# A change to a kernel

A Trainium2 kernel in raw Bass. Each change is traced through the code before it is run; then its result is given, and at the end why.

## The inputs

From the reference program:

~~~python
D_MODEL = 1024
BATCH = 1
SEQ = 1024
DEPTH = 1
DEC_BATCH = 8
DEC_SEQ = 8
PAST_LEN = 4096
PAGE_SIZE = 128
N_HEADS = 8
KV_HEADS = 2
HPG = N_HEADS // KV_HEADS
HEAD_DIM = 64
ATT_W = N_HEADS * HEAD_DIM
KV_W = KV_HEADS * HEAD_DIM
N_BRANCH = 3
L_CMP = 32
L_SEL = 64
CMP_PER_SEL = L_SEL // L_CMP
N_SEL = 16
N_FORCED = 3
N_TOP = N_SEL - N_FORCED
WINDOW = 512
Q_BLK = 128
SCALE = HEAD_DIM ** -0.5
ROT_DIM = HEAD_DIM // 4
ROPE_THETA = 500000.0
POOL_WINDOWS = (2, 4, 8, 16)
POOL_GROUPS = len(POOL_WINDOWS)
POOL_W = D_MODEL - ATT_W
POOL_GC = POOL_W // POOL_GROUPS
POOL_HIST = max(POOL_WINDOWS) - 1
MIX_W = ATT_W + POOL_W
OFF_KVC = ATT_W
OFF_KVS = OFF_KVC + 2 * KV_W
OFF_KVW = OFF_KVS + 2 * KV_W
OFF_GATE = OFF_KVW + 2 * KV_W
OFF_POOL = OFF_GATE + N_HEADS * N_BRANCH
IN_W = OFF_POOL + POOL_W
D_FF = -(-8 * D_MODEL // (3 * 256)) * 256
EPS = 1e-6
NEG = -1e30
kernel_name = 'nsa_pool_parallel_hybrid_step'
_drawn_inputs = setup_inputs
def setup_inputs(seed: int = 0) -> dict:
    key = jax.random.key(seed)
    ks = jax.random.split(key, 24)
    n_pages = PAST_LEN // PAGE_SIZE
    n_pool = (5 * DEC_BATCH * n_pages + 3) // 4
    win_buf = min(WINDOW, PAST_LEN)
    nrm = jax.random.normal
    f32 = jnp.float32
    page_table = jax.random.permutation(ks[7], n_pool)[:DEC_BATCH * n_pages]
    page_table = page_table.reshape(DEC_BATCH, n_pages).astype(jnp.int32)
    return {
        'x_prompt': nrm(ks[0], (BATCH, SEQ, D_MODEL), f32),
        'x_sample': nrm(ks[1], (DEC_BATCH, DEC_SEQ, D_MODEL), f32),
        'cache_kv_cmp': nrm(ks[2], (DEPTH, n_pool, PAGE_SIZE, 2, KV_HEADS, HEAD_DIM), f32),
        'cache_kv_sel': nrm(ks[3], (DEPTH, n_pool, PAGE_SIZE, 2, KV_HEADS, HEAD_DIM), f32),
        'cache_kv_win': nrm(ks[4], (DEPTH, DEC_BATCH, win_buf, 2, KV_HEADS, HEAD_DIM), f32),
        'state_pool': nrm(ks[5], (DEPTH, DEC_BATCH, POOL_HIST, POOL_W), f32),
        'page_table': page_table,
        'g_pre_mix': 1.0 + 0.1 * nrm(ks[8], (DEPTH, D_MODEL), f32),
        'g_post_mix': 1.0 + 0.1 * nrm(ks[9], (DEPTH, D_MODEL), f32),
        'g_pre_ffn': 1.0 + 0.1 * nrm(ks[10], (DEPTH, D_MODEL), f32),
        'g_post_ffn': 1.0 + 0.1 * nrm(ks[11], (DEPTH, D_MODEL), f32),
        'w_in': nrm(ks[12], (DEPTH, D_MODEL, IN_W), f32) * D_MODEL ** -0.5,
        'cmp_pos': (1.0 + 0.1 * nrm(ks[13], (DEPTH, L_CMP, 2, HEAD_DIM), f32)) / L_CMP,
        'w_cmp': nrm(ks[14], (DEPTH, 2, HEAD_DIM, HEAD_DIM), f32) * HEAD_DIM ** -0.5,
        'w_pool': nrm(ks[15], (DEPTH, POOL_GROUPS, POOL_GC, POOL_GC), f32) * POOL_GC ** -0.5,
        'pool_scale': 1.0 + 0.1 * nrm(ks[16], (DEPTH, POOL_W), f32),
        'w_out': nrm(ks[17], (DEPTH, MIX_W, D_MODEL), f32) * MIX_W ** -0.5,
        'w_gate': nrm(ks[18], (DEPTH, D_MODEL, D_FF), f32) * D_MODEL ** -0.5,
        'w_up': nrm(ks[19], (DEPTH, D_MODEL, D_FF), f32) * D_MODEL ** -0.5,
        'w_down': nrm(ks[20], (DEPTH, D_FF, D_MODEL), f32) * D_FF ** -0.5,
    }
def setup_inputs(seed=0):
    import zlib
    import numpy as np
    out = dict(_drawn_inputs(seed))
    spreads = {}
    factors = {'cmp_pos': 7.414}
    for name, (base, spread) in spreads.items():
        noise = np.random.default_rng([zlib.crc32(name.encode()), seed]).standard_normal(out[name].shape)
        drawn = base * np.exp(spread * noise) if base else spread * noise
        out[name] = __import__('jax').numpy.asarray(drawn.astype(out[name].dtype))
    for name, factor in factors.items():
        out[name] = (out[name] * factor).astype(out[name].dtype)
    return out
~~~

## The kernel

This version passes the check below. Parts that the changes do not touch are left out, as marked.

~~~python
from contextlib import ExitStack
import concourse.bass as bass
from concourse import mybir
F32 = mybir.dt.float32
F16 = mybir.dt.float16
I32 = mybir.dt.int32
U32 = mybir.dt.uint32
ALU = mybir.AluOpType
ACT = mybir.ActivationFunctionType
AX = mybir.AxisListType.X
P = 128
D = 1024
KD = D // P
SEQ = 1024
NT = SEQ // P
SB, ST = 8, 8
NS = SB * ST
TOK = SEQ + NS
TILES = NT + 1
PAST = 4096
# ... lines 21 to 23 left out
H, G, HPG, HD = 8, 2, 4, 64
ATT = H * HD
KV = G * HD
KVR = 2 * KV
LC, LS = 32, 64
WIN = 512
# ... lines 30 to 36 left out
ZKV = 3 * KVR + NGATE
# ... lines 38 to 40 left out
NEG = -1e30
SCALE = HD ** -0.5
WS = 32.0
ROT = 16
# ... lines 45 to 47 left out
RAW = 4
CONST = {}
_n = 0
# ... lines 51 to 57 stand in the diff
NEARLY = CONST["win_mask"][0]
def constants():
    import numpy as np
    c = np.zeros((P, NCONST), np.float32)
    def put(name, a):
        o, w = CONST[name]
        a = np.asarray(a, np.float32)
        c[:a.shape[0], o:o + w] = a.reshape(a.shape[0], w)
# ... lines 66 to 83 left out
    rg, rj, rt = r // 32, r // 8 % 4, r % 8
# ... lines 85 to 88 left out
    put("head_mask", np.repeat((rg * 4 + rj)[:, None] == np.arange(H)[None, :], 3, axis=1))
    put("cmp_off", (p % 4)[:, None] * NCH + np.arange(NCH)[None, :])
# ... lines 91 to 101 stand in the diff
    def __init__(self, eng, sem):
        self.eng, self.sem, self.base, self.n = eng, sem, 0, 0
    def __call__(self, ins):
        ins.then_inc(self.sem, 1)
        self.n += 1
        self.eng.wait_ge(self.sem, self.base + self.n)
    def loop(self, count, per):
        start = self.base + self.n
        return start, start + count * per
    def at(self, base):
        self.base, self.n = base, 0
def program(nc, a, out):
    ctx = ExitStack()
    with ctx:
        sem_names = {}
        def sem(name):
            if name not in sem_names:
                sem_names[name] = ctx.enter_context(nc.semaphore(name))
            return sem_names[name]
        arena = ctx.enter_context(nc.sbuf_tensor("arena", [P, 52400], F32))
        psum = ctx.enter_context(nc.psum_tensor("psum", [P, 8, 512], F32))
# ... lines 123 to 146 left out
        z_all = keep(TILES, ZKV)
# ... lines 148 to 153 left out
        after_tokens = keep.at
# ... lines 155 to 171 left out
        assert tokens_at + IN_SLOTS * INW <= summ_at
        raw_in = [arena[:, tokens_at + k * INW:tokens_at + (k + 1) * INW] for k in range(IN_SLOTS)]
# ... lines 174 to 192 stand in the diff
        hist = rs(PW)
        prod_p = rs(NT, KVR)
# ... lines 195 to 218 left out
        neg_m = rp(4)
        row_sum = rp(4)
# ... lines 221 to 249 stand in the diff
        ident = const("ident")
        rope_tab = const("rope").rearrange("p (t r) -> p t r", t=TILES)
# ... lines 252 to 267 left out
        pe_due = sem("pe_due")
# ... lines 269 to 273 left out
        def bank(b):
            return psum[:, b, :]
# ... lines 276 to 390 left out
        def setup_dve(dve, step, rotate):
# ... lines 392 to 482 left out
            step(nc.vector.memset(sel_mask, 0.0))
# ... lines 484 to 489 stand in the diff
            step(nc.vector.reciprocal(cmp_sum, cmp_sum))
# ... lines 491 to 496 left out
            for i in range(NT):
                dve.wait_ge(pc_applied, i + 1)
                for g in range(G):
                    c = i * H + g * HPG
                    ins = nc.vector.tensor_tensor(mixT[:, 0:HPG, i * P + g * HD:i * P + (g + 1) * HD],
                                                  bank(i)[:, g * 256:(g + 1) * 256].rearrange("p (j d) -> p j d", j=HPG),
                                                  cmp_sum[:, c:c + HPG].unsqueeze(2).broadcast_to([P, HPG, HD]), ALU.mult)
# ... lines 504 to 511 stand in the diff
            pool.wait_ge(setup_pe_done, 3)
            fix = const("pool_fix").rearrange("p (k h) -> p k h", k=4)
            for k in range(4):
                src = uT[:, k, :]
                for n in range(k + 1):
                    d = 1 << n
                    dst = pool_a[n % 2]
                    step(nc.gpsimd.tensor_tensor(dst[:, 2 * d - 1:PCOL], src[:, 2 * d - 1:PCOL], src[:, d - 1:PCOL - d], ALU.add))
                    src = dst
# ... lines 521 to 524 left out
        y_done, y_saved = sem("y_done"), sem("y_saved")
# ... lines 526 to 544 left out
        s_done, m_ready, p_ready, t_done, pv_done, o_used, q_ready = (sem(n) for n in (
            "s_done", "m_ready", "p_ready", "t_done", "pv_done", "o_used", "q_ready"))
        pT_saved = [sem(f"pT_saved{x}") for x in range(2)]
        NPASS = 0
# ... lines 549 to 592 left out
        def every_pass(eng, step_of, chain=None):
# ... lines 594 to 625 left out
            def turn(qt, j, p, n):
                x = p % 2
                y, half, _ = qt.group(j, p, n)
                if n == 0:
                    pe.wait_ge(p_ready, qt.count(j, p) + 3)
                pe.wait_ge(pT_saved[y], half + 1)
                for m, block in enumerate(qt.groups[p][n]):
                    ins = pe.transpose(bank(4 + y)[:, m * P:(m + 1) * P], probs[x][:, block[4]:block[4] + P], ident)
                ins.then_inc(t_done, 1)
# ... lines 635 to 700 left out
            def soften(qt, j, p, turned):
                x = p % 2
                if turned is not None:
                    act.wait_ge(t_done, turned)
                act.wait_ge(m_ready, qt.count(j, p) + 1)
                for u, (kind, g) in enumerate(qt.passes[p]):
                    n = qt.keys[kind][1] * P
                    S = psum[:, 2 * x:2 * x + 2, :].rearrange("p a n -> p (a n)")[:, u * 512:u * 512 + n]
                    ins = nc.scalar.activation(probs[x][:, u * 512:u * 512 + n], S, ACT.Exp, bias=neg_m[:, 2 * x + u:2 * x + u + 1],
                                               accum_out=row_sum[:, 2 * x + u:2 * x + u + 1])
                ins.then_inc(p_ready, 1)
# ... lines 712 to 728 left out
        def prompt_dve(dve, step):
# ... lines 730 to 747 left out
            def weights(qt, j, p):
# ... lines 749 to 757 left out
            def mix(qt, j, p):
                x = p % 2
                dve.wait_ge(pv_done, qt.count(j, p) + 1)
                dve.wait_ge(o_used, qt.count(j, p) + 2)
                for u, (_, g) in enumerate(qt.passes[p]):
                    head = mixT[:, bass.ds(j, 1), qt.i * P + g * HD:qt.i * P + (g + 1) * HD].rearrange("p a d -> p (a d)")
                    ins = nc.vector.scalar_tensor_tensor(head, bank(6 + x)[:, u * HD:(u + 1) * HD], coef[:, 2 * x + u:2 * x + u + 1],
                                                         head, ALU.mult, ALU.add)
                ins.then_inc(o_used, 1)
# ... lines 767 to 782 left out
            first = q_tiles[0]
# ... lines 784 to 786 left out
            every_pass(dve, step_of, step)
# ... lines 788 to 1027 stand in the diff
        h2T = parts(rf(KD * TOK), KD)
        fT = arena[:, h2T_at:h2T_at + KD * TOK].rearrange("p (k n) -> p k n", k=KD)
# ... lines 1030 to 1035 left out
        rt = Region(after_tokens + KD * TOK)
        w_out = parts(rt(KD * D), KD)
# ... lines 1038 to 1062 left out
        mix_ready, o_done, o_std, x1_done, x1_std, xn_ready, h2_turned, h2_ready = (sem(n) for n in (
# ... lines 1064 to 1066 left out
        act_mixed, act_high = sem("act_mixed"), sem("act_high")
        gu_loaded, gu_done, silu_done, act_ready = sem("gu_loaded"), sem("gu_done"), sem("silu_done"), sem("act_ready")
        down_loaded, down_done, down_saved = sem("down_loaded"), sem("down_done"), sem("down_saved")
# ... lines 1070 to 1142 left out
        def ffn_pe(pe):
# ... lines 1144 to 1156 left out
            def turn(t, s):
                n = rows_of(t)
                pe.wait_ge(xn_ready, t + 1)
                if isinstance(t, int) and t:
                    pe.wait_ge(h2_read, t)
                for k in range(KD):
                    ins = pe.transpose(bank(4 + k // 4)[:, k % 4 * P:k % 4 * P + n], xn[s][0:n, k * P:(k + 1) * P], ident[0:n, 0:n])
                ins.then_inc(h2_turned, 1)
# ... lines 1165 to 1193 left out
            with pe.Fori(0, KD // 2) as m:
                for s in range(2):
                    pe.wait_ge(down_split, m * 2 + s + 1)
                    for c, (c0, c1) in enumerate(TC):
                        pe.wait_ge(down_saved, m * 6 + (3 * s + c + 1))
                        product(bank(3 * s + c), d_parts[s], actT, FT, c0, c1).then_inc(down_done, 1)
# ... lines 1200 to 1213 left out
            turn_back(NT, 0)
        def ffn_act(act):
# ... lines 1216 to 1223 stand in the diff
            def rms(src, s, n, junk, col, done, step, eps="eps"):
                step(nc.scalar.activation(junk, src, ACT.Square, accum_out=col(0)))
                nc.scalar.activation(col(1), col(0), ACT.Sqrt, scale=1.0 / D, bias=const(eps)[0:n]).then_inc(done, 1)
            step = Chain(act, sem("act_norm_step"))
            def norms(t, s):
                n = rows_of(t)
                act.wait_ge(o_done, t + 3)
# ... lines 1231 to 1234 left out
            def high(t, s):
                n = rows_of(t)
                act.wait_ge(h2_read, t + 1)
                nc.scalar.activation(h2T[0][:, :, bass.ds(t * P, n)], h2_f[s][:, :, 0:n], ACT.Copy).then_inc(h2_high, 1)
# ... lines 1239 to 1245 left out
            start, end = step.loop(7, 2)
# ... lines 1247 to 1260 left out
            def gate(f, s):
                for c, (c0, c1) in enumerate(TC):
                    act.wait_ge(gu_done, f * 3 + (c + 1))
                    act.wait_ge(act_ready, f * 3 + (c + 1))
                    nc.scalar.activation(silu_out[c][:, 0:c1 - c0], bank(2 * c)[:, 0:c1 - c0], ACT.Silu, scale=1.0 / WS).then_inc(silu_done, 1)
                    act.wait_ge(act_mixed, f * 3 + (c + 4))
                    nc.scalar.activation(actT[0][:, bass.ds(f, 1), c0:c1].rearrange("p a n -> p (a n)"),
                                         silu_out[c][:, 0:c1 - c0], ACT.Copy).then_inc(act_high, 1)
# ... lines 1269 to 1281 left out
            def down(k, s):
                for c, (c0, c1) in enumerate(TC):
                    act.wait_ge(down_done, k * 3 + (c + 1))
                    nc.scalar.activation(fT[:, bass.ds(k, 1), c0:c1].rearrange("p a n -> p (a n)"),
                                         bank(3 * s + c)[:, 0:c1 - c0], ACT.Copy, scale=1.0 / WS).then_inc(down_saved, 1)
# ... lines 1287 to 1298 left out
            start, end = step.loop(NT, 1)
# ... lines 1300 to 1304 left out
            norm_f(NT, 0)
        def ffn_dve(dve, step):
# ... lines 1307 to 1313 stand in the diff
            def wide(s, n):
                return psum[0:n, 2 * s:2 * s + 2, :].rearrange("p a n -> p (a n)")
            def x1_of(t, n):
                return x1[0:n, t, :] if isinstance(t, int) else x1[0:n, bass.ds(t, 1), :].rearrange("p a d -> p (a d)")
            def residual(t, s, loads):
# ... lines 1319 to 1324 left out
                nc.vector.tensor_tensor(x1_of(t, n), x1_of(t, n), x_res[s][0:n, :], ALU.add).then_inc(x1_done, 1)
            def normed(t, s):
# ... lines 1327 to 1330 left out
                nc.vector.tensor_scalar(xn[s][0:n, :], x1_of(t, n), c(3), None, ALU.mult).then_inc(xn_ready, 1)
# ... lines 1332 to 1389 left out
            def finish(t, s, stores):
# ... lines 1391 to 1396 left out
                nc.vector.tensor_tensor(y_slot[s][0:n, :], y_slot[s][0:n, :], x1_of(t, n), ALU.add).then_inc(y_ready, 1)
            start, end = step.loop(NT, 2)
# ... lines 1399 to 1403 left out
            finish(NT, 0, 16 * (NT // 2 + 1))
        block = ctx.enter_context(nc.Block())
# ... lines 1406 to 1413 stand in the diff
            ptab = a["page_table"].rearrange("b j -> j b")
# ... lines 1415 to 1421 left out
            sp.dma_start(cmp_pos, a["cmp_pos"].rearrange("o l c d -> o (l c) d").broadcast_to([P, 2 * LC, HD])).then_inc(misc_loaded, 16)
# ... lines 1423 to 1429 left out
            sp.dma_start(win_out[:, 0:WIN - ST, :], new_win[:, ST:WIN, :]).then_inc(stored, 16)
            pool_out = out["pool_sample"].rearrange("l b h c -> (l b) h c")
            pool_in = a["state_pool"].rearrange("l b h c -> (l b) h c")
            sp.dma_start(pool_out[:, 0:HIST - ST, :], pool_in[:, ST:HIST, :]).then_inc(stored, 16)
# ... lines 1434 to 1449 left out
            for name, c0 in (("kv_cmp", 0), ("kv_sel", KVR)):
                dst = out[name + "_prompt"].rearrange("l b (t p) k g d -> p (l b t) (k g d)", p=P)
                sp.dma_start(dst, z_all[:, 0:NT, c0:c0 + KVR]).then_inc(stored, 16)
                dst = out[name + "_sample"].rearrange("l b t k g d -> (l b t) (k g d)")
# ... lines 1454 to 1646 left out
            def turn(t, s):
                pe.wait_ge(x_scaled, t + 1)
                for k in range(KD):
                    ins = pe.transpose(xT_ps[:, k, :], x_slot[s][:, k * P:(k + 1) * P], ident)
                ins.then_inc(xT_done, 1)
# ... lines 1652 to 1716 left out
~~~

## The check

Each version is built for the chip and then run in the instruction-level simulator with its race detector on. The run must end, and the outputs must be finite and agree with the reference within bounds. A version can fail by a data race, a semaphore race, a deadlock, NaN or inf, wrong values, a read of memory that it has not written, or a refusal by the build. The simulator fills memory that was never written with NaN and refuses most reads of bytes that still belong to an earlier tile.

## Change 1, to the kernel above

~~~diff
--- before.py
+++ after.py
@@ -51,7 +51,7 @@
 for _name, _w in (("ident", 128), ("rope", TILES * 2 * ROT), ("rope_cmp", 2 * ROT), ("causal", 128),
                   ("far", 128), ("cmp_mask", NT * NC_P), ("place", 60), ("jsum", 64), ("pool_fix", 4 * HIST),
                   ("head_mask", NGATE), ("cmp_off", NCH), ("sel_off", 2), ("eps", 1), ("eps_ws", 1),
-                  ("win_mask", WIN), ("new_mask", SB * NS), ("gate_pick", SB * NS)):
+                  ("win_mask", WIN // 2), ("new_mask", SB * NS), ("gate_pick", SB * NS)):
     CONST[_name] = (_n, _w)
     _n += _w
 NCONST = _n
@@ -91,11 +91,13 @@
     put("sel_off", (p % 4)[:, None] * 2 + np.arange(2)[None, :])
     put("eps", np.full((P, 1), EPS))
     put("eps_ws", np.full((P, 1), EPS * WS * WS))
-    tok = (np.arange(P)[None, :] * 4 + np.arange(4)[:, None]).reshape(-1)
-    put("win_mask", np.where(tok[None, :] > rt[:, None], 0.0, NEG))
+    row, half = p % NS, p // NS
+    rt2 = row % 8
+    tok = np.arange(P)[None, None, :] * 4 + 2 * half[:, None, None] + np.arange(2)[None, :, None]
+    put("win_mask", np.where(tok > rt2[:, None, None], 0.0, NEG))
     kb, kt = r // 8, r % 8
     b = np.arange(SB)
-    put("new_mask", np.where((kb[None, None, :] == b[None, :, None]) & (kt[None, None, :] <= rt[:, None, None]), 0.0, NEG))
+    put("new_mask", np.where((kb[None, None, :] == b[None, :, None]) & (kt[None, None, :] <= rt2[:, None, None]), 0.0, NEG))
     put("gate_pick", ((r // 8)[:, None, None] == b[None, :, None]) & ((r % 8)[:, None, None] == rt[None, None, :]))
     return c
 class Chain:
@@ -174,19 +176,21 @@
         r2 = Region(after_tokens)
         mixT = r2(KD, TOK)
         late = r2(NCONST - NEARLY)
+        scores_at = r2.at - CONST["gate_pick"][1]
         w_pool = r2(4, P)
         w_cmp = r2(2, P)
         ckT_p = r2(G, NC_P)
         cv_p = r2(KV)
         ckT_s = r2(SB, P)
+        assert scores_at + PAST // 2 + NS + WIN // 2 <= r2.at
         cv_s = r2(SB, KV)
         p_cmp = r2(SB, P)
         sel_mask = r2(SB, P)
         q_bd = r2(SB, NS)
         g_mix = r2(SB, 3)
-        v_new = r2(2, KV)
+        v_new = r2(2, KV + 1)
         kT_new = r2(2, NS)
-        raw_sel = [r2(LC, KVR), None]
+        raw_sel = [r2(LC, KVR)]
         work_at = r2.at
         rs = Region(work_at - LC * KVR)
         pos_rep = rs(2, HD)
@@ -221,29 +225,26 @@
         coef = rp(4)
         pool_a = [summ.rearrange("p b r -> p (b r)")[:, 0:PCOL], rp(PCOL)]
         rq = Region(tokens_at)
-        raw_sel[1] = rq(LC, KVR)
-        s_all = rq(PAST + 2 * NS + WIN)
-        kT_cur = [rq(4 * P) for _ in range(2)]
-        pT_s = [rq(8, NS) for _ in range(2)]
+        raw_sel += [rq(LC, KVR) for _ in range(2)]
+        S_W = PAST // 2 + NS + WIN // 2
+        s_all = [Region(scores_at)(S_W), rq(S_W)]
         raw_win = [rq(4, KVR) for _ in range(2)]
         assert rq.at <= after_tokens
-        rows_b = rq.at
-        assert rows_b + 3 * D <= after_tokens
         rq = Region(work_at)
-        q_s = [rq(NS) for _ in range(2)]
-        pc_s = [rq(P) for _ in range(2)]
-        c_max = rq(12)
+        kT_cur = [rq(4 * P) for _ in range(4)]
+        pT_s = [rq(4, P) for _ in range(3)]
+        c_max = rq(8)
+        top = rq(2)
+        top_other = rq(2)
         neg_s = rq(2)
-        sum_s = rq(6)
-        coef_s = rq(6)
+        coef_s = rq(4)
         o_s = rq(HD)
-        raw_out = [rq(KD - 3, D), arena[:, rows_b:rows_b + 3 * D].rearrange("p (k n) -> p k n", k=3)]
+        raw_out = raw_sel[2].rearrange("p c r -> p (c r)").rearrange("p (k n) -> p k n", k=KD)
         pt_i = ctx.enter_context(nc.sbuf_tensor("pt_i", [P, SB], I32))
         pt_f = ctx.enter_context(nc.sbuf_tensor("pt_f", [P, SB], F32))
         idx_f = ctx.enter_context(nc.sbuf_tensor("idx_f", [P, SB, NCH], F32))
         cmp_idx = ctx.enter_context(nc.sbuf_tensor("cmp_idx", [P, SB * NCH], I32))
         sel_idx = ctx.enter_context(nc.sbuf_tensor("sel_idx", [P, (SB + 1) * 2], I32))
-        sel_cur = [[ctx.enter_context(nc.sbuf_tensor(f"sel_cur{s}{h}", [P, 1], I32)) for h in range(2)] for s in range(2)]
         def const(name):
             o, w = CONST[name]
             return cst[:, o:o + w] if o < NEARLY else late[:, o - NEARLY:o - NEARLY + w]
@@ -484,6 +485,7 @@
             step(nc.vector.tensor_scalar(
                 sel_mask[0:NS, :, 2:P - 2].rearrange("p b (n c) -> p b n c", c=2),
                 cand[2][0:NS, :, 0:NCAND].unsqueeze(3).broadcast_to([NS, SB, NCAND, 2]), -0.5, NEG, ALU.is_ge, ALU.mult))
+            step(nc.vector.tensor_copy(sel_mask[NS:P], sel_mask[0:NS]))
             dve.wait_ge(pc_exp, 1)
             step(nc.vector.tensor_reduce(cmp_sum.rearrange("p (t h) -> p t h", t=NT), pc, AX, ALU.add))
             step(nc.vector.tensor_scalar(cmp_sum, cmp_sum, 1e-30, None, ALU.max))
@@ -504,8 +506,9 @@
             ins.then_inc(setup_dve_done, 1)
         def setup_pool(pool, step):
             projection_over(pool)
+            nc.gpsimd.memset(v_new[0:NS, :, 0:1], 1.0)
             for c, c0 in enumerate((KVR, 2 * KVR)):
-                nc.gpsimd.tensor_copy(v_new[0:NS, c, :], z_all[0:NS, NT, c0 + KV:c0 + 2 * KV])
+                nc.gpsimd.tensor_copy(v_new[0:NS, c, 1:KV + 1], z_all[0:NS, NT, c0 + KV:c0 + 2 * KV])
             nc.gpsimd.tensor_copy(kT_new[:, 0, :], ksT[:, SEQ:TOK])
             nc.gpsimd.tensor_copy(kT_new[:, 1, :], kwT[:, SEQ:TOK]).then_inc(new_saved, 1)
             pool.wait_ge(hist_in, 1)
@@ -788,240 +791,288 @@
             save_heads(dve, copy, 0)
         sel_rows = a["cache_kv_sel"].rearrange("l n (r c) k g d -> (l n r) (c k g d)", c=LC // 2)
         out_loaded = sem("out_loaded")
-        sel_loaded, win_loaded = [sem("sel_loaded0"), sem("sel_loaded1")], [sem("win_loaded0"), sem("win_loaded1")]
-        sel_cur_ready, sel_due, rows_ready = sem("sel_cur_ready"), sem("sel_due"), sem("rows_ready")
-        k_turned, kT_ready, chunk_done, chunk_saved = sem("k_turned"), sem("kT_ready"), sem("chunk_done"), sem("chunk_saved")
-        top_ready, w_ready, pt_done, sample_pv, sample_mixed, o_turned, sample_saved = (sem(n) for n in (
-            "top_ready", "w_ready", "pt_done", "sample_pv", "sample_mixed", "o_turned", "sample_saved"))
+        sel_loaded = [sem(f"sel_loaded{s}") for s in range(3)]
+        win_loaded = [sem("win_loaded0"), sem("win_loaded1")]
+        ones_set, k_turned, kT_ready, chunk_done, chunk_saved = (sem(n) for n in ("ones_set", "k_turned", "kT_ready", "chunk_done", "chunk_saved"))
+        top_ready, w_ready, pt_done, values_done, sample_mixed, o_turned, sample_saved = (sem(n) for n in (
+            "top_ready", "w_ready", "pt_done", "values_done", "sample_mixed", "o_turned", "sample_saved"))
         pt_saved = [sem(f"pt_saved{x}") for x in range(2)]
-        NKC = PAST // 512
-        NEW_AT, WIN_AT = PAST, PAST + 2 * NS
-        PARTS = [(0, 1024), (1024, 2048), (2048, 3072), (3072, PAST + NS), (PAST + NS, PAST + 2 * NS + WIN)]
+        NEW_AT, WIN_AT = PAST // 2, PAST // 2 + NS
+        NPAIR = 4
+        TURNS = [0, 4, 1, 5, 2, 6, 3, 7, 8]
+        def saved_group(n):
+            b, q = divmod(n, 5)
+            return (pt_saved[0], 3 * b + q // 2 + 1) if q % 2 == 0 else (pt_saved[1], 2 * b + q // 2 + 1)
         def tokens_over(eng):
             eng.wait_ge(y_done, 4)
+            eng.wait_ge(q_ready, NT * HPG + 1)
+            eng.wait_ge(o_used, NPASS + 2)
             eng.wait_ge(stored, 16 * n_token_stores[0])
         def sample_sp(sp):
             win_rows = a["cache_kv_win"].rearrange("l b (p r) k g d -> (l b) p r (k g d)", r=4)
             tokens_over(sp)
-            for s in range(2):
-                sp.dma_start(raw_win[s], win_rows[s]).then_inc(win_loaded[s], 16)
-            sp.wait_ge(o_used, NPASS + 2)
-            sp.wait_ge(q_ready, NT * HPG + 1)
-            sp.wait_ge(y_saved, 4)
+            for b in range(SB):
+                if b >= 2:
+                    sp.wait_ge(values_done, 5 * (b - 1))
+                sp.dma_start(raw_win[b % 2], win_rows[b]).then_inc(win_loaded[b % 2], 16)
             for g in range(G):
-                sp.dma_start(raw_out[0][g * HD:(g + 1) * HD, 0:4, :],
+                sp.dma_start(raw_out[g * HD:(g + 1) * HD, 0:4, :],
                              a["w_out"][0, g * HPG * HD:(g + 1) * HPG * HD, :].rearrange("(j d) n -> d j n", d=HD)).then_inc(out_loaded, 16)
             pool_rows = a["w_out"][0, ATT:ATT + PW, :].rearrange("(k p) n -> p k n", p=P)
-            sp.dma_start(raw_out[0][:, 4:5, :], pool_rows[:, 0:1, :]).then_inc(out_loaded, 16)
-            sp.dma_start(raw_out[1], pool_rows[:, 1:4, :]).then_inc(out_loaded, 16)
-            with sp.Fori(0, SB // 2 - 1) as m:
-                for s in range(2):
-                    sp.wait_ge(sample_pv, m * 2 + s + 1)
-                    sp.dma_start(raw_win[s], win_rows[m * 2 + s + 2]).then_inc(win_loaded[s], 16)
+            sp.dma_start(raw_out[:, 4:KD, :], pool_rows).then_inc(out_loaded, 16)
         def sample_pool(pool):
-            def load(b, s):
+            def load(b):
+                if b >= 3:
+                    pool.wait_ge(values_done, 5 * (b - 2))
                 for h in range(2):
-                    nc.gpsimd.tensor_copy(sel_cur[s][h][:], sel_idx[:, bass.ds(b * 2 + h, 1)]).then_inc(sel_cur_ready, 1)
-                pool.wait_ge(sel_cur_ready, b * 2 + 2)
-                pool.sem_inc(sel_due, 1)
-                for h in range(2):
-                    nc.gpsimd.indirect_dma_start(raw_sel[s][:, h * LC // 2:(h + 1) * LC // 2, :].rearrange("p c r -> p (c r)"), None,
-                                                 sel_rows, bass.IndirectOffsetOnAxis(ap=sel_cur[s][h][:], axis=0)).then_inc(sel_loaded[s], 16)
-            def rows(b, s):
-                nc.gpsimd.tensor_copy(q_s[s], q_bd[:, bass.ds(b, 1), :].rearrange("p a n -> p (a n)"))
-                nc.gpsimd.tensor_copy(pc_s[s][0:NS], p_cmp[0:NS, bass.ds(b, 1), :].rearrange("p a n -> p (a n)")).then_inc(rows_ready, 1)
-            prompt_pool(pool, lambda: load(0, 0))
+                    nc.gpsimd.indirect_dma_start(raw_sel[b % 3][:, h * LC // 2:(h + 1) * LC // 2, :].rearrange("p c r -> p (c r)"), None, sel_rows,
+                                                 bass.IndirectOffsetOnAxis(ap=sel_idx[:, 2 * b + h:2 * b + h + 1], axis=0)).then_inc(sel_loaded[b % 3], 16)
+            def ones(b):
+                pool.wait_ge(k_turned, 9 * b + 9)
+                nc.gpsimd.memset(raw_sel[b % 3][:, :, KV - 1:KV], 1.0)
+                nc.gpsimd.memset(raw_win[b % 2][:, :, KV - 1:KV], 1.0).then_inc(ones_set, 1)
+            prompt_pool(pool, lambda: load(0))
             tokens_over(pool)
-            pool.wait_ge(o_used, NPASS + 2)
-            for s in range(2):
-                rows(s, s)
-            load(1, 1)
-            with pool.Fori(0, SB // 2 - 1) as m:
-                for s in range(2):
-                    b = m * 2 + s
-                    pool.wait_ge(sample_pv, b + 1)
-                    load(b + 2, s)
-                    nc.gpsimd.tensor_copy(q_s[s], q_bd[:, bass.ds(b + 2, 1), :].rearrange("p a n -> p (a n)"))
-                    nc.gpsimd.tensor_copy(pc_s[s][0:NS], p_cmp[0:NS, bass.ds(b + 2, 1), :].rearrange("p a n -> p (a n)")).then_inc(rows_ready, 1)
-        def pt_group(m, s, q):
-            k = 5 * s + q
-            return k % 2, m * 5 + k // 2, m * 10 + k
+            load(1)
+            load(2)
+            ones(0)
+            for b in range(1, SB):
+                ones(b)
+                if b + 2 < SB:
+                    load(b + 2)
         def sample_pe(pe):
             pe.wait_ge(y_saved, 4)
             pe.wait_ge(new_saved, 1)
+            def turn_k(b, i):
+                n = 9 * b + i
+                c = TURNS[i]
+                if n >= 2:
+                    pe.wait_ge(kT_ready, n - 1)
+                if i == 0:
+                    pe.wait_ge(sel_loaded[b % 3], 32 * (b // 3 + 1))
+                if c == 8:
+                    pe.wait_ge(win_loaded[b % 2], 16 * (b // 2 + 1))
+                for r in range(4):
+                    src = raw_win[b % 2][:, r, 0:KV] if c == 8 else raw_sel[b % 3][:, 4 * c + r, 0:KV]
+                    ins = pe.transpose(bank(4 + n % 2)[:, r * P:(r + 1) * P], src, ident)
+                ins.then_inc(k_turned, 1)
+            def scores(b, q):
+                n = 5 * b + q
+                if n >= 2:
+                    pe.wait_ge(chunk_saved, n - 1)
+                B = bank(n % 2)
+                if q < NPAIR:
+                    pe.wait_ge(kT_ready, 9 * b + 2 * q + 2)
+                    for h in range(2):
+                        ins = pe.matmul(B[h * NS:(h + 1) * NS, :], q_bd[:, b, :], kT_cur[(2 * q + h) % 4], start=True, stop=True)
+                else:
+                    pe.wait_ge(kT_ready, 9 * b + 9)
+                    for h in range(2):
+                        pe.matmul(B[h * NS:(h + 1) * NS, 0:WIN // 2], q_bd[:, b, :], kT_cur[0][:, h * WIN // 2:(h + 1) * WIN // 2], start=True, stop=True)
+                    for h in range(2):
+                        ins = pe.matmul(B[h * NS:(h + 1) * NS, WIN // 2:WIN // 2 + NS], q_bd[:, b, :], kT_new[:, h, :], start=True, stop=True)
+                ins.then_inc(chunk_done, 1)
             def turn_out(b):
-                pe.wait_ge(sample_mixed, b + 2)
-                pe.sem_inc(pe_due, 1)
+                pe.wait_ge(sample_mixed, b + 1)
+                if b:
+                    pe.wait_ge(sample_saved, b)
                 pe.transpose(bank(7)[0:HD, 0:NS], o_s[0:NS, :], ident[0:NS, 0:NS]).then_inc(o_turned, 1)
-            def sample(m, s, first=False):
-                b = m * 2 + s
-                pe.wait_ge(rows_ready, b + 1)
-                pe.wait_ge(sel_loaded[s], m * 32 + 32)
-                def turn(c):
-                    x = (s + c) % 2
-                    pe.wait_ge(kT_ready, m * 18 + (9 * s + c + 1))
-                    if c == NKC:
-                        pe.wait_ge(win_loaded[s], m * 16 + 16)
-                    src = raw_win[s] if c == NKC else raw_sel[s][:, 4 * c:4 * c + 4, :]
-                    for r in range(4):
-                        ins = pe.transpose(bank(4 + x)[:, r * P:(r + 1) * P], src[:, r, 0:KV], ident)
-                    ins.then_inc(k_turned, 1)
-                def scores(c):
-                    y = c % 2
-                    pe.wait_ge(chunk_saved, m * 20 + (10 * s + c + 1))
-                    if c <= NKC:
-                        pe.wait_ge(kT_ready, m * 18 + (9 * s + c + 3))
-                        pe.matmul(bank(y)[0:NS, :], q_s[s], kT_cur[(s + c) % 2], start=True, stop=True).then_inc(chunk_done, 1)
-                    else:
-                        pe.matmul(bank(y)[0:NS, 0:2 * NS], q_s[s], kT_new.rearrange("p c n -> p (c n)"), start=True, stop=True).then_inc(chunk_done, 1)
-                for c in range(NKC + 1):
-                    turn(c)
-                    if c == 1 and not first:
-                        turn_out(b - 1)
-                    if c:
-                        scores(c - 1)
-                scores(NKC)
-                scores(NKC + 1)
-                def turn_p(q):
-                    x, half, _ = pt_group(m, s, q)
-                    pe.wait_ge(w_ready, m * 10 + (5 * s + q + 1))
-                    pe.wait_ge(pt_saved[x], half + 1)
-                    pe.sem_inc(pe_due, 1)
-                    B = bank(2 + x)
-                    if q < 4:
-                        for r in range(8):
-                            c = q * 1024 + r * P
-                            ins = pe.transpose(B[:, r * NS:(r + 1) * NS], s_all[0:NS, c:c + P], ident[0:NS, 0:NS])
-                    else:
-                        for r in range(2):
-                            pe.transpose(B[0:NS, r * NS:(r + 1) * NS], s_all[0:NS, NEW_AT + r * NS:NEW_AT + (r + 1) * NS], ident[0:NS, 0:NS])
-                        for r in range(4):
-                            pe.transpose(B[:, (2 + r) * NS:(3 + r) * NS], s_all[0:NS, WIN_AT + r * P:WIN_AT + (r + 1) * P], ident[0:NS, 0:NS])
-                        ins = pe.transpose(B[:, 6 * NS:7 * NS], pc_s[s][0:NS, :], ident[0:NS, 0:NS])
-                    ins.then_inc(pt_done, 1)
-                O = bank(6)[0:NS, :]
-                def values(q):
-                    x, half, _ = pt_group(m, s, q)
-                    pe.wait_ge(pt_saved[x], half + 2)
-                    if q == 0:
-                        pe.wait_ge(sample_mixed, b + 1)
-                    pe.sem_inc(pe_due, 1)
-                    if q < 4:
-                        for r in range(8):
-                            pe.matmul(O[:, 0:KV], pT_s[x][:, r, :], raw_sel[s][:, q * 8 + r, KV:2 * KV], start=(q + r == 0), stop=False)
-                        return
-                    pe.matmul(O[:, 0:KV], pT_s[x][0:NS, 0, :], v_new[0:NS, 0, :], start=False, stop=True)
-                    pe.matmul(O[:, KV:2 * KV], pT_s[x][0:NS, 1, :], v_new[0:NS, 1, :], start=True, stop=False)
-                    for r in range(4):
-                        pe.matmul(O[:, KV:2 * KV], pT_s[x][:, 2 + r, :], raw_win[s][:, r, KV:2 * KV], start=False, stop=(r == 3))
-                    pe.matmul(O[:, 2 * KV:3 * KV], pT_s[x][:, 6, :], cv_s[:, bass.ds(b, 1), :].rearrange("p a n -> p (a n)"),
-                              start=True, stop=True).then_inc(sample_pv, 1)
+            def all_scores(b):
+                for i in range(4):
+                    turn_k(b, i)
+                scores(b, 0)
+                turn_k(b, 4)
+                turn_k(b, 5)
+                scores(b, 1)
+                if b >= 2:
+                    turn_out(b - 2)
+                turn_k(b, 6)
+                turn_k(b, 7)
+                scores(b, 2)
+                turn_k(b, 8)
+                scores(b, 3)
+                scores(b, 4)
+            def turn_p(b, q):
+                n = 5 * b + q
+                if n >= 2:
+                    pe.wait_ge(*saved_group(n - 2))
+                pe.wait_ge(w_ready, n + 1)
+                B = bank(2 + n % 2)
+                src = s_all[b % 2]
+                if q < 4:
+                    for k in range(4):
+                        c = (4 * q + k) * P
+                        ins = pe.transpose(B[:, k * P:(k + 1) * P], src[:, c:c + P], ident)
+                else:
+                    for k in range(2):
+                        pe.transpose(B[:, k * P:(k + 1) * P], src[:, WIN_AT + k * P:WIN_AT + (k + 1) * P], ident)
+                    pe.transpose(B[:, 2 * P:2 * P + NS], p_cmp[0:NS, b, :], ident[0:NS, 0:NS])
+                    ins = pe.transpose(B[0:NS, 2 * P + NS:3 * P + NS], src[:, NEW_AT:NEW_AT + NS], ident)
+                ins.then_inc(pt_done, 1)
+            O = bank(6)[0:NS, :]
+            def values(b, q):
+                n = 5 * b + q
+                pe.wait_ge(*saved_group(n))
+                if q == 0:
+                    pe.wait_ge(ones_set, b + 1)
+                    if b:
+                        pe.wait_ge(sample_mixed, b)
+                weights = pT_s[n % 3]
+                if q < 4:
+                    for k in range(4):
+                        for h in range(2):
+                            ins = pe.matmul(O[:, 0:KV + 1], weights[:, k, h * NS:(h + 1) * NS], raw_sel[b % 3][:, 16 * h + 4 * q + k, KV - 1:2 * KV],
+                                            start=(q + k + h == 0), stop=False)
+                    ins.then_inc(values_done, 1)
+                    return
+                flat = weights.rearrange("p k n -> p (k n)")
+                new_at = 2 * P + NS
+                pe.matmul(O[:, 0:KV + 1], flat[0:NS, new_at:new_at + NS], v_new[0:NS, 0, :], start=False, stop=True)
+                for k in range(2):
+                    for h in range(2):
+                        pe.matmul(O[:, KV + 1:2 * KV + 2], weights[:, k, h * NS:(h + 1) * NS], raw_win[b % 2][:, 2 * h + k, KV - 1:2 * KV],
+                                  start=(k + h == 0), stop=False)
+                pe.matmul(O[:, KV + 1:2 * KV + 2], flat[0:NS, new_at + NS:new_at + 2 * NS], v_new[0:NS, 1, :], start=False, stop=True)
+                pe.matmul(O[:, 2 * KV + 2:3 * KV + 2], flat[:, 2 * P:2 * P + NS], cv_s[:, b, :], start=True, stop=True).then_inc(values_done, 1)
+            def all_values(b):
+                turn_p(b, 0)
+                turn_p(b, 1)
                 for q in range(5):
-                    turn_p(q)
-                    if q:
-                        values(q - 1)
-                values(4)
-            sample(0, 0, first=True)
-            with pe.Fori(0, SB // 2 - 1) as m:
-                sample(m, 1)
-                sample(m + 1, 0)
-            sample(SB // 2 - 1, 1)
+                    values(b, q)
+                    if q + 2 < 5:
+                        turn_p(b, q + 2)
+            all_scores(0)
+            for b in range(1, SB):
+                all_scores(b)
+                all_values(b - 1)
+            turn_out(SB - 2)
+            all_values(SB - 1)
             turn_out(SB - 1)
-        def save_p(eng, copy, x, m, s):
-            for q in range(5):
-                if pt_group(0, s, q)[0] != x:
-                    continue
-                eng.wait_ge(pt_done, pt_group(m, s, q)[2] + 1)
-                flat = pT_s[x].rearrange("p r n -> p (r n)")
-                if q < 4:
-                    ins = copy(flat, bank(2 + x))
-                else:
-                    copy(flat[0:NS, 0:2 * NS], bank(2 + x)[0:NS, 0:2 * NS])
-                    ins = copy(flat[:, 2 * NS:7 * NS], bank(2 + x)[:, 2 * NS:7 * NS])
-                ins.then_inc(pt_saved[x], 1)
+        def save_p(eng, copy, b, q):
+            n = 5 * b + q
+            eng.wait_ge(pt_done, n + 1)
+            if n >= 3:
+                eng.wait_ge(values_done, n - 2)
+            flat = pT_s[n % 3].rearrange("p k n -> p (k n)")
+            B = bank(2 + n % 2)
+            if q < 4:
+                ins = copy(flat, B)
+            else:
+                c = 2 * P + NS
+                copy(flat[:, 0:c], B[:, 0:c])
+                ins = copy(flat[0:NS, c:c + P], B[0:NS, c:c + P])
+            ins.then_inc(pt_saved[q % 2], 1)
         def sample_act(act):
             copy = lambda o, x: nc.scalar.activation(o, x, ACT.Copy)
             tokens_over(act)
-            with act.Fori(0, SB // 2) as m:
-                for s in range(2):
-                    b = m * 2 + s
-                    for c in range(NKC + 1):
-                        x = (s + c) % 2
-                        act.wait_ge(k_turned, m * 18 + (9 * s + c + 1))
-                        copy(kT_cur[x], bank(4 + x)).then_inc(kT_ready, 1)
-                    act.wait_ge(top_ready, b + 1)
-                    for q, (c0, c1) in enumerate(PARTS):
-                        nc.scalar.activation(s_all[0:NS, c0:c1], s_all[0:NS, c0:c1], ACT.Exp, bias=neg_s[0:NS, q // 4:q // 4 + 1],
-                                             accum_out=sum_s[0:NS, q:q + 1]).then_inc(w_ready, 1)
-                    save_p(act, copy, 1, m, s)
+            def save_k(b, i):
+                n = 9 * b + i
+                act.wait_ge(k_turned, n + 1)
+                freed = 5 * b if i < 4 else 5 * b + (3 if i == 8 else (i - 4) // 2 + 1)
+                if freed:
+                    act.wait_ge(chunk_done, freed)
+                copy(kT_cur[i % 4], bank(4 + n % 2)).then_inc(kT_ready, 1)
+            def soften(b):
+                act.wait_ge(top_ready, b + 1)
+                S = s_all[b % 2]
+                for q in range(NPAIR):
+                    part = S[:, q * 512:(q + 1) * 512]
+                    nc.scalar.activation(part, part, ACT.Exp, bias=neg_s[:, 0:1]).then_inc(w_ready, 1)
+                part = S[:, WIN_AT:WIN_AT + WIN // 2]
+                nc.scalar.activation(part, part, ACT.Exp, bias=neg_s[:, 1:2])
+                for h in range(2):
+                    r = slice(h * NS, (h + 1) * NS)
+                    part = S[r, NEW_AT:NEW_AT + NS]
+                    ins = nc.scalar.activation(part, part, ACT.Exp, bias=neg_s[r, h:h + 1])
+                ins.then_inc(w_ready, 1)
+            for b in range(SB):
+                for i in range(9):
+                    save_k(b, i)
+                if b:
+                    for q in (0, 2, 4):
+                        save_p(act, copy, b - 1, q)
+                soften(b)
+            for q in (0, 2, 4):
+                save_p(act, copy, SB - 1, q)
         def sample_dve(dve, step):
             tokens_over(dve)
             dve.wait_ge(late_loaded, 16)
-            per = (NKC + 2) + 8
-            start, end = step.loop(SB, per)
             def save_out(b):
                 dve.wait_ge(o_turned, b + 1)
                 for h in range(2):
-                    ins = nc.vector.tensor_copy(mixT[h * HD:(h + 1) * HD, 0:4, bass.ds(b * ST + SEQ, ST)],
+                    ins = nc.vector.tensor_copy(mixT[h * HD:(h + 1) * HD, 0:4, SEQ + b * ST:SEQ + (b + 1) * ST],
                                                 bank(7)[0:HD, h * 32:(h + 1) * 32].rearrange("p (k t) -> p k t", k=4))
                 ins.then_inc(sample_saved, 1)
-            def sample(m, s, first=False):
-                b = m * 2 + s
-                if not first:
-                    save_out(b - 1)
-                step.at(start + b * per)
-                for c in range(NKC + 2):
-                    dve.wait_ge(chunk_done, m * 20 + (10 * s + c + 1))
-                    B = bank(c % 2)[0:NS, :]
-                    if c < NKC:
-                        dst = s_all[0:NS, c * 512:(c + 1) * 512]
-                        mask = sel_mask[0:NS, bass.ds(b, 1), :].broadcast_to([NS, 4, P])
-                        ins = nc.vector.tensor_tensor(dst.rearrange("p (r n) -> p r n", r=4), B.rearrange("p (r n) -> p r n", r=4), mask, ALU.add)
-                    elif c == NKC:
-                        dst = s_all[0:NS, WIN_AT:WIN_AT + WIN]
-                        ins = nc.vector.tensor_tensor(dst, B, const("win_mask")[0:NS], ALU.add)
-                    else:
-                        dst = s_all[0:NS, NEW_AT:NEW_AT + 2 * NS]
-                        mask = const("new_mask")[0:NS].rearrange("p (b n) -> p b n", b=SB)[:, bass.ds(b, 1), :].broadcast_to([NS, 2, NS])
-                        ins = nc.vector.tensor_tensor(dst.rearrange("p (r n) -> p r n", r=2), B[:, 0:2 * NS].rearrange("p (r n) -> p r n", r=2), mask, ALU.add)
-                    ins.then_inc(chunk_saved, 1)
-                    dve.wait_ge(chunk_saved, m * 20 + (10 * s + c + 3))
-                    if c <= NKC:
-                        step(nc.vector.tensor_reduce(c_max[0:NS, c:c + 1], dst, AX, ALU.max))
-                    else:
-                        step(nc.vector.tensor_reduce(c_max[0:NS, 9:11], dst.rearrange("p (r n) -> p r n", r=2), AX, ALU.max))
-                step(nc.vector.tensor_tensor(c_max[0:NS, 7:8], c_max[0:NS, 7:8], c_max[0:NS, 9:10], ALU.max))
-                step(nc.vector.tensor_tensor(c_max[0:NS, 10:11], c_max[0:NS, 10:11], c_max[0:NS, 8:9], ALU.max))
-                step(nc.vector.tensor_reduce(neg_s[0:NS, 0:1], c_max[0:NS, 0:8], AX, ALU.max, negate=True))
-                nc.vector.tensor_scalar(neg_s[0:NS, 1:2], c_max[0:NS, 10:11], -1.0, None, ALU.mult).then_inc(top_ready, 1)
-                save_p(dve, nc.vector.tensor_copy, 0, m, s)
-                dve.wait_ge(sample_pv, b + 1)
-                step(nc.vector.tensor_reduce(sum_s[0:NS, 5:6], sum_s[0:NS, 0:4], AX, ALU.add))
-                step(nc.vector.reciprocal(coef_s[0:NS, 0:2], sum_s[0:NS, 4:6]))
-                gate = lambda r: g_mix[0:NS, bass.ds(b, 1), r:r + 1].rearrange("p a n -> p (a n)")
-                nc.vector.tensor_tensor(coef_s[0:NS, 2:3], coef_s[0:NS, 0:1], gate(2), ALU.mult)
-                nc.vector.tensor_copy(coef_s[0:NS, 4:5], gate(0))
-                step(nc.vector.tensor_tensor(coef_s[0:NS, 3:4], coef_s[0:NS, 1:2], gate(1), ALU.mult))
+            def masked(b):
+                S = s_all[b % 2]
+                if b >= 2:
+                    dve.wait_ge(pt_done, 5 * (b - 1))
+                for q in range(NPAIR):
+                    n = 5 * b + q
+                    dve.wait_ge(chunk_done, n + 1)
+                    dst = S[:, q * 512:(q + 1) * 512]
+                    nc.vector.tensor_tensor(dst.rearrange("p (r n) -> p r n", r=4), bank(n % 2).rearrange("p (r n) -> p r n", r=4),
+                                            sel_mask[:, b, :].unsqueeze(1).broadcast_to([P, 4, P]), ALU.add).then_inc(chunk_saved, 1)
+                    dve.wait_ge(chunk_saved, n + 1)
+                    step(nc.vector.tensor_reduce(c_max[:, q:q + 1], dst, AX, ALU.max))
+                n = 5 * b + NPAIR
+                dve.wait_ge(chunk_done, n + 1)
+                win, new = S[:, WIN_AT:WIN_AT + WIN // 2], S[:, NEW_AT:NEW_AT + NS]
+                mask = const("new_mask").rearrange("p (b n) -> p b n", b=SB)[:, b, :]
+                step(nc.vector.tensor_tensor(win, bank(n % 2)[:, 0:WIN // 2], const("win_mask"), ALU.add))
+                nc.vector.tensor_tensor(new, bank(n % 2)[:, WIN // 2:WIN // 2 + NS], mask, ALU.add).then_inc(chunk_saved, 1)
+                dve.wait_ge(chunk_saved, n + 1)
+            def highest(b):
+                S = s_all[b % 2]
+                if b:
+                    dve.wait_ge(w_ready, 5 * b)
+                step(nc.vector.tensor_reduce(top[:, 0:1], c_max[:, 0:NPAIR], AX, ALU.max))
+                step(nc.vector.tensor_reduce(top[:, 1:2], S[:, WIN_AT:WIN_AT + WIN // 2], AX, ALU.max))
+                step(nc.vector.tensor_reduce(c_max[:, 4:5], S[:, NEW_AT:NEW_AT + NS], AX, ALU.max))
+                for h in range(2):
+                    r = slice(h * NS, (h + 1) * NS)
+                    ins = nc.vector.tensor_tensor(top[r, h:h + 1], top[r, h:h + 1], c_max[r, 4:5], ALU.max)
+                step(ins)
+                step(nc.vector.tensor_copy(top_other[0:NS, :], top[NS:P, :]))
+                step(nc.vector.tensor_tensor(top[0:NS, :], top[0:NS, :], top_other[0:NS, :], ALU.max))
+                step(nc.vector.tensor_scalar(neg_s[0:NS, :], top[0:NS, :], -1.0, None, ALU.mult))
+                nc.vector.tensor_copy(neg_s[NS:P, :], neg_s[0:NS, :]).then_inc(top_ready, 1)
+            def mix(b):
+                O = bank(6)
+                dve.wait_ge(values_done, 5 * b + 5)
+                if b:
+                    dve.wait_ge(o_turned, b)
+                step(nc.vector.reciprocal(coef_s[0:NS, 0:2], O[0:NS, 0:2 * (KV + 1)].rearrange("p (c n) -> p c n", c=2)[:, :, 0]))
+                step(nc.vector.tensor_tensor(coef_s[0:NS, 0:2], coef_s[0:NS, 0:2], g_mix[0:NS, b, 1:3], ALU.mult))
                 for g in range(G):
                     r = slice(32 * g, 32 * g + 32)
-                    ins = nc.vector.tensor_scalar(o_s[r, :], bank(6)[r, g * HD:(g + 1) * HD], coef_s[r, 3:4], None, ALU.mult)
+                    ins = nc.vector.tensor_scalar(o_s[r, :], O[r, 1 + g * HD:1 + (g + 1) * HD], coef_s[r, 0:1], None, ALU.mult)
                 step(ins)
                 for g in range(G):
                     r = slice(32 * g, 32 * g + 32)
-                    ins = nc.vector.scalar_tensor_tensor(o_s[r, :], bank(6)[r, KV + g * HD:KV + (g + 1) * HD], coef_s[r, 2:3], o_s[r, :], ALU.mult, ALU.add)
+                    c = KV + 2 + g * HD
+                    ins = nc.vector.scalar_tensor_tensor(o_s[r, :], O[r, c:c + HD], coef_s[r, 1:2], o_s[r, :], ALU.mult, ALU.add)
                 step(ins)
                 for g in range(G):
                     r = slice(32 * g, 32 * g + 32)
-                    ins = nc.vector.scalar_tensor_tensor(o_s[r, :], bank(6)[r, 2 * KV + g * HD:2 * KV + (g + 1) * HD], coef_s[r, 4:5], o_s[r, :], ALU.mult, ALU.add)
+                    c = 2 * KV + 2 + g * HD
+                    ins = nc.vector.scalar_tensor_tensor(o_s[r, :], O[r, c:c + HD], g_mix[r, b, 0:1], o_s[r, :], ALU.mult, ALU.add)
                 ins.then_inc(sample_mixed, 1)
-                assert step.n == per, step.n
-            sample(0, 0, first=True)
-            with dve.Fori(0, SB // 2 - 1) as m:
-                sample(m, 1)
-                sample(m + 1, 0)
-            sample(SB // 2 - 1, 1)
+            for b in range(SB):
+                masked(b)
+                if b >= 2:
+                    save_out(b - 2)
+                if b:
+                    for q in (1, 3):
+                        save_p(dve, nc.vector.tensor_copy, b - 1, q)
+                highest(b)
+                if b:
+                    mix(b - 1)
+            save_out(SB - 2)
+            for q in (1, 3):
+                save_p(dve, nc.vector.tensor_copy, SB - 1, q)
+            mix(SB - 1)
             save_out(SB - 1)
-            step.at(end)
         rf = Region(tokens_at)
         x1 = rf(TILES, D)
         h2T_at = rf.at
@@ -1216,8 +1267,8 @@
             attention_over(act)
             def wide(s, n):
                 return psum[0:n, 2 * s:2 * s + 2, :].rearrange("p a n -> p (a n)")
-            raw_out_k = lambda k: raw_out[0][:, k, :] if k < KD - 3 else raw_out[1][:, k - KD + 3, :]
-            act.wait_ge(out_loaded, 64)
+            raw_out_k = lambda k: raw_out[:, k, :]
+            act.wait_ge(out_loaded, 48)
             for k in range(KD):
                 nc.scalar.activation(w_out[0][:, k, :], raw_out_k(k), ACT.Copy, scale=WS).then_inc(out_high, 1)
             act.wait_ge(out_split, KD)
@@ -1307,7 +1358,7 @@
             attention_over(dve)
             for k in range(KD):
                 dve.wait_ge(out_high, k + 1)
-                nc.vector.scalar_tensor_tensor(w_out[1][:, k, :], raw_out[0][:, k, :] if k < KD - 3 else raw_out[1][:, k - KD + 3, :],
+                nc.vector.scalar_tensor_tensor(w_out[1][:, k, :], raw_out[:, k, :],
                                                WS, w_out[0][:, k, :], ALU.mult, ALU.subtract).then_inc(out_split, 1)
             dve.wait_ge(out_split, KD)
             dve.wait_ge(g_loaded, 16)
@@ -1406,8 +1457,7 @@
         @block.sync
         def _(sp):
             for free, n in ((kT_saved, 1), (uT_saved, 1), (z_saved, 1), (u_stored, 16), (p_ready, 2), (o_used, 2),
-                            (pT_saved[0], 1), (pT_saved[1], 1), (kT_ready, 2), (chunk_saved, 2), (pt_saved[0], 1),
-                            (pt_saved[1], 1), (sample_mixed, 1), (o_done, 2), (act_ready, 3), (act_mixed, 3), (down_saved, 6),
+                            (pT_saved[0], 1), (pT_saved[1], 1), (o_done, 2), (act_ready, 3), (act_mixed, 3), (down_saved, 6),
                             (f_turned, 2), (y_stored[0], 16), (y_stored[1], 16)):
                 sp.sem_inc(free, n)
             sp.dma_start(cst, a["consts"][:, 0:NEARLY]).then_inc(const_loaded, 16)
~~~

### Trace

1. Hunks in order.
 - Constants: `win_mask` goes 512→256 wide; `win_mask` and `new_mask` get 128 rows.
 - Layout: `s_all[0]` lies over old setup buffers; `raw_sel` has three slots; `s_all[1]` and `raw_win` sit in the tokens region; `kT_cur`×4 and `pT_s`×3 sit at `work_at`; `raw_out` = slot 2; `sel_cur` is removed.
 - `sel_mask` is copied to the upper rows; `v_new` gets a ones column.
 - The sample phase is rewritten and unrolled: banks 0/1 scores, 2/3 P transposes, 4/5 K transposes, 6 values, 7 output.
 - FFN reads `raw_out` with `out_loaded` 48; sample semaphore presets are dropped.

2. Constants. `tok` is [128,2,128] = 4p+2·half+k, 256 wide per row. Window rows are loaded `p r` with r=4, and scores half h takes `kT_cur[0]` columns h·256 on, so r=2h and 2h+1: token 4p+2h+k. This matches. `new_mask` broadcasts to [128,8,64] against the old 64-key `kt` and fills its 512 columns.

3. Does `s_all[0]` fit? `S_W` = 2048+64+256 = 2368. The overlay has gate_pick 512, w_pool 512, w_cmp 256, `ckT_p` 2·NC_P, cv_p 128 and ckT_s 1024: 2432 plus `ckT_p`. The assert holds. The first DVE write follows `y_done` 4 and `late_loaded` 16, which cover the pool product and the late constant DMA. The other old readers belong to setup, in left-out lines.

4. Tokens region: 3·... is wrong; only two slots are there, 16384 + 2368 + 2048 = 20800 words. The old total with `rows_b` was 17024+3072 = 20096, so growth is 704 words. `after_tokens` is left out, so the assert's margin cannot be formed.

5. Can `raw_out` clobber a live slot? Slot 2 serves samples 2 and 5. SP's last loop wait, b=7, is `values_done` 30 = all of samples 0..5. Samples 6 and 7 use slots 0 and 1. Three DMAs give 48. The later `x1` overlaps slot 2 (words 8192 to 9216), but DVE writes it after its own `out_split, KD` wait. That closes it.

6. Selected loads. `load(3)` waits 5, sample 0's last value group, and reuses slot 0; `load(7)` waits 25, sample 4, slot 1. `sel_loaded[b % 3]` is awaited at 32(b//3+1), the full count of both DMAs. The index is now `sel_idx[:, 2b:2b+1]` directly; its earlier copy had no extra wait either, and the writer is left out. Neither `q_bd` nor `p_cmp` is copied now. PE's first score waits `kT_ready` 2 from ACT, behind `o_used, NPASS + 2`, hence behind DVE's setup; pool's side comes through `new_saved` and `sel_loaded`.

7. The removed `rows_ready` wait gave PE the full `o_used` before bank 4. Now `turn_k(0,0)` writes bank 4 after `y_saved` 4, `new_saved` and `sel_loaded`. Prompt `turn` uses banks 4/5 for probability transposes, whose saved copies PE consumes through `pT_saved`; mixes read 6/7. Values and output reach 6/7 only after ACT's or DVE's `tokens_over`. No printed reader of 4/5 stays exposed; `save_heads` banks are left out, and the old pool gate did not include `q_ready`.

8. K pipeline. TURNS puts chunks q and q+4 at i=2q and 2q+1, slots (2q+h)%4. `save_k` i=0..3 waits chunk 5b, including the previous window scores; i=4,5 wait 5b+1; i=6,7 wait 5b+2; i=8, overwriting slot 0 of pair 2, waits 5b+3. PE issues scores 2 before turn 8, so no cycle. Bank reuse: turn n waits `kT_ready` n-1, meaning n-2 saved. Score n waits `chunk_saved` n-1 likewise; DVE increments five per sample.

9. Two halves in one score bank: outputs are partitions 0..63 and 64..127. The Trainium skill's "PSUM" page says that a starting matmul clears bits only in its quadrants of the bank, and bits rather than data. The second pair at columns 256..319 therefore leaves finished window columns intact.

10. Softmax. `highest` waits `w_ready` 5b, so `neg_s` is free. New keys fold into column h of half h, the halves are merged through `top_other` on partitions 0..63, then copied up. Both inputs of each DVE maximum share a start quadrant. ACT uses column 0 for selected, 1 for window, `h` for new. Agrees with placement.

11. P pipeline, b=0: turn 0, turn 1, value 0, turn 2, value 1, turn 3, value 2, turn 4. ACT saves 0, 2, 4 and DVE 1, 3. Sample 3, q=4: n=19, counter 0 at 12 = 3·3+3. Slot n%3 needs group n-3 consumed: `values_done` n-2 = 17; value 16 precedes turn 19 on PE. Fine. `s_all[b%2]` is overwritten after `pt_done` 5(b-1), all five transposes of b-2.

12. Values. Weight block k, half h pairs with row 16h+4q+k, the row scored there. Column `KV-1` becomes 1.0 after `k_turned` 9b+9, when every K transpose is complete; `ones_set` b+1 gates reading. Could pool block this? `ones(2)` follows `load(3)`, which needs `all_values(0)`; PE reaches that after `all_scores(1)`, needing only slot 1. Values 1 needs `ones(1)`, already issued. No cycle.

13. Bank 6 groups: 0..128, 129..257 and 258..385 columns, opened only after the previous one ended. The sums are at 0 and 129; `[:, :, 0]` picks them. `g_mix` 1:3 multiplies selected then window, matching the old pairing. For q=4 the new-key block at 320..447 has 64 rows, and `save_p` copies exactly those. Each mix instruction has at most one PSUM tensor input.

14. Output. `turn_out(b)` waits mixed b+1 and saved b; `mix(b)` waits `o_turned` b. In iteration b=2, `turn_out(0)` needs `mix(0)`, done in DVE iteration 1; its save follows `masked(2)`, which PE does not hold back. Tail: `turn_out(6)` needs `mix(6)` from iteration 7 and `save_out(5)`; then values 7, `mix(7)`, `turn_out(7)`. It ends.

15. `raw_win[b%2]` reload waits 5(b-1), sample b-2 done, and the old ones column is overwritten only then. `kT_cur` and `pT_s` in the old prompt work area are first written after `o_used, NPASS + 2` and `y_done` 4. The removed presets match waits that now start from zero; `attention_over` is left out.

16. Forecast: no printed line fails. The riskiest new access is the ones memset over K columns feeding the denominators, closed by `pool.wait_ge(k_turned, 9 * b + 9)` and `pe.wait_ge(ones_set, b + 1)`. Residual doubt lies in the tokens-region assert and setup readers in unseen lines. A pass is expected.

Verdict before the run: it passes the check (chance of passing: 79 in 100).

### Result

The version passed the check.

## Why change 1 passed

A near version failed with a data race:

~~~text
RaceCondition: Single-core race (core 0)
WRITE(arena) without proper synchronization with prior op READ(arena) which is Pool instruction #165, but this WRITE is only synchronized with Pool instructions through #163. The current op is SDMA packets on SWDGE queue 0 (qPoolDynamic) engines 0,1,2,3,4,5,6,7,8,9,10,11,12,13,14,15 (#68 on engine 0).
Prior Instruction I-826 :  PL TensorTensor out=[dt.float32@arena_set+49534:[[52400, 128], [1, 128]]] in=[dt.float32@arena_set:R[Pool_tmp_824][[52400, 128], [1, 128]], dt.float32@arena_set+49663:[[52400, 128], [0, 128]]] op=AluOpType.mult  update:S[q_ready]++1
[cut]
~~~

From that version to this one:

~~~diff
--- before.py
+++ after.py
@@ -806,4 +806,6 @@
         def tokens_over(eng):
             eng.wait_ge(y_done, 4)
+            eng.wait_ge(q_ready, NT * HPG + 1)
+            eng.wait_ge(o_used, NPASS + 2)
             eng.wait_ge(stored, 16 * n_token_stores[0])
         def sample_sp(sp):
~~~

The easiest place to break is where Pool turns from prompt work to sample loads. After `tokens_over(pool)` it issues `load(1)` and `load(2)` into slots of the tokens region. They are writes by SDMA engines. Pool's own program order does not make them wait for its earlier compute instructions: the message states that the write is synchronized only through #163 while the read is #165. The Trainium skill's "GPSIMD Engine Reference" likewise says that consecutive Pool instructions are not a barrier between cores.

In this version `eng.wait_ge(q_ready, NT * HPG + 1)` sits in `tokens_over`. The racing TensorTensor carries `update:S[q_ready]++1`, so that wait holds the loads until its read has completed. The near version lacked it in `tokens_over` and raced on exactly such a read. The message prints no destination for the DMA, so `load(1)` or `load(2)` is likely, not named.

The kernel before the change had no `q_ready` wait in Pool's gate either. Its `load` waited on `sel_cur_ready` from index copies issued after the prompt work, which likely protected it. The change deletes that wait. `eng.wait_ge(o_used, NPASS + 2)` was added as well; no run shown removes it alone.

On a chip. No chip run of this version is shown, and a pass in the simulator leaves that open.

The trace in hindsight. The forecast was right, but the trace's closing risk, the ones column, is not the risk that the near version hit. Step 7 came closest: it notes that the old Pool gate lacked `q_ready`, but does not ask what then held Pool's own DMA writes. Step 6 says of the index copy "had no extra wait either"; true before the copy, but it passes over the removed `pool.wait_ge(sel_cur_ready, b * 2 + 2)` after it. Step 15 credits `o_used` and `y_done` and leaves out `q_ready`. The slot, semaphore and column counts of steps 8, 11, 13 and 14 hold. Steps 3, 4, 7 and 15 leaned on left-out lines; the pass settles, for the simulator, the tokens-region assert and the setup readers.

To carry over. When a change removes small Pool instructions together with a wait on their completion, check that each later DMA issued from Pool still comes behind a wait or an explicit drain that covers the last Pool compute instruction that reads the bytes it overwrites.
